# A change to a kernel

A Trainium2 kernel in raw Bass. Each change is traced through the code before it is run; then its result is given, and at the end why.

## The inputs

From the reference program:

~~~python
D_MODEL = 1024
BATCH = 1
SEQ = 256
DEPTH = 1
DEC_BATCH = 8
DEC_SEQ = 1
PAST_LEN = 1024
PAGE_SIZE = 128
CONV_WIDTH = D_MODEL // 4
CONV_K = 3
ATTN_HEAD_DIM = 64
ATTN_HEADS = (D_MODEL - CONV_WIDTH) // ATTN_HEAD_DIM
ATTN_WIDTH = ATTN_HEADS * ATTN_HEAD_DIM
D_MIX = CONV_WIDTH + ATTN_WIDTH
D_IN_PROJ = 3 * CONV_WIDTH + 3 * ATTN_WIDTH
DILATED_PATTERNS = ((128, 1), (512, 4), (2048, 16))
WINDOW_MAX = max(w for w, _ in DILATED_PATTERNS)
ATTN_SCALE = 1.0 / math.sqrt(ATTN_HEAD_DIM)
N_BUCKETS = 32
MAX_DISTANCE = WINDOW_MAX
MEM_TOKENS = 256
MEM_HEADS = 4
MEM_HEAD_DIM = D_MODEL // MEM_HEADS
MEM_WIDTH = MEM_HEADS * MEM_HEAD_DIM
MEM_SCALE = 1.0 / math.sqrt(MEM_HEAD_DIM)
N_EXPERTS = 32
TOP_K = 4
D_FF = D_MODEL
SWIGLU_LIMIT = 7.0
SWIGLU_ALPHA = 1.702
EXPERT_BLOCK = 128
LN_EPS = 1e-5
DEEPNORM_ALPHA = (2 * DEPTH) ** 0.25
DEEPNORM_BETA = (8 * DEPTH) ** -0.25
NEG_INF = -1e30
kernel_name = 'hymba_conv_dilated_attn_moe_decoder_step'
~~~

The reference program's inputs, by name, type and shape:

~~~text
x_prompt: float32 [1, 256, 1024]
x_sample: float32 [8, 1, 1024]
mem_prompt: float32 [1, 256, 1024]
cache_win_k: float32 [1, 8, 1024, 12, 64]
cache_win_v: float32 [1, 8, 1024, 12, 64]
state_conv: float32 [1, 8, 2, 256]
cache_mem_k: float32 [1, 8, 256, 4, 256]
cache_mem_v: float32 [1, 8, 256, 4, 256]
rel_bias_table: float32 [32, 12]
w_in: float32 [1, 1024, 3072]
w_conv: float32 [1, 3, 256]
w_out: float32 [1, 1024, 1024]
ln1_g: float32 [1, 1024]
ln1_b: float32 [1, 1024]
w_mem_q: float32 [1, 1024, 1024]
w_mem_k: float32 [1, 1024, 1024]
w_mem_v: float32 [1, 1024, 1024]
w_mem_o: float32 [1, 1024, 1024]
ln2_g: float32 [1, 1024]
ln2_b: float32 [1, 1024]
w_router: float32 [1, 1024, 32]
b_router: float32 [1, 32]
w_gate_up: float32 [1, 32, 1024, 2048]
b_gate_up: float32 [1, 32, 2048]
w_down: float32 [1, 32, 1024, 1024]
b_down: float32 [1, 32, 1024]
ln3_g: float32 [1, 1024]
ln3_b: float32 [1, 1024]
~~~

## The kernel

This version passes the check below. Parts that the changes do not touch are left out, as marked.

~~~python
import math
from contextlib import ExitStack
import numpy as np
import concourse.bass as bass
from concourse import mybir
F32 = mybir.dt.float32
BF16 = mybir.dt.bfloat16
F32R = mybir.dt.float32r
I32 = mybir.dt.int32
ALU = mybir.AluOpType
ACT = mybir.ActivationFunctionType
AX = mybir.AxisListType
P = 128
D = 1024
DC = D // P
NP_ = 256
NS = 8
T = NP_ + NS
TCH = [(0, P), (P, P), (2 * P, NS)]
CW = 256
H = 12
E = 64
AW = H * E
HP = H // 2
NPROJ = 3 * CW + 3 * AW
MH = 4
MT = 256
NX = 32
TOPK = 4
SLOTS = 64
EPS = 1e-5
ALPHA = 2 ** 0.25
PAST = 1024
PATTERNS = ((128, 1), (512, 4), (2048, 16))
# ... lines 35 to 41 stand in the diff
XSTART = 5
# ... lines 43 to 49 stand in the diff
    return sum(1 for w, s in PATTERNS if 0 <= d <= w and d % s == 0)
def bucket(d):
    half = 16
    if d < half:
# ... lines 54 to 84 left out
def stream():
    s = [("xp", 0)] + [("win", i) for i in range(4)] + [("mp", 0)] + [("win", i) for i in range(4, 12)]
    rows = lambda i: [("qb", i), ("wk", 2 * i), ("wk", 2 * i + 1)]
    s += rows(0) + [("wmv", 0)] + rows(1) + [("wmv", i) for i in range(1, 4)] + rows(2)
    s += [("wmk", i) for i in range(2)] + rows(3) + [("wmk", i) for i in range(2, 4)]
    s += [("wv", b) for b in range(NS)]
# ... lines 91 to 97 stand in the diff
NPRE = len(STREAM)
NATB = (4, 4, 6, 0, 2, 4, 6, 4)
KEYS_AT = (1, 2, 4, 5, 6, 7, 8, 10)
# ... lines 101 to 104 left out
def decoder_layer(nc, x_prompt, x_sample, mem_prompt, cache_win_k, cache_win_v, state_conv, cache_mem_k,
# ... lines 106 to 109 left out
    with ctx:
        def sem(name):
            return ctx.enter_context(nc.semaphore(name))
# ... lines 113 to 119 left out
        arena = ctx.enter_context(nc.sbuf_tensor("arena", [P, ARENA], F32))
# ... lines 121 to 125 left out
        ps = ctx.enter_context(nc.psum_tensor("ps", [P, 8, 512], F32))
        psf = ps[:, :, :].rearrange("p b n -> p (b n)")
# ... lines 128 to 149 left out
        ident = con("ident")
# ... lines 151 to 153 left out
        def tiny(n):
            a = cut[0]
            cut[0] += n
            assert cut[0] <= 700
            return small[:, a:a + n]
        a_xT = region(DC * T)
        xT = view(a_xT, DC, T)
        a_xh = region(3 * D)
        xh = view(a_xh, 3, D)
# ... lines 163 to 173 left out
        mixT = view(a_mix, DC, T)
        a_memT = region(DC * MT)
        memT = view(a_memT, DC, MT)
        memkT = view(a_memT, DC, MT)
        memk_nat = view(a_xh, 2, D)
# ... lines 179 to 208 left out
        gcol, bcol = ([par[:, 6 + DC * (2 * i + j):6 + DC * (2 * i + j) + DC] for i in range(2)] for j in range(2))
# ... lines 210 to 213 left out
        mv = tiny(6).rearrange("p (t n) -> p t n", t=3)
        rstd = tiny(6).rearrange("p (t n) -> p t n", t=3)
        tab = tiny(H)
        tab8 = tiny(NS * H)
        bsm = tiny(2 * H).rearrange("p (c h) -> p c h", c=2)
        brc = tiny(1)
        bself = tiny(1)
        warm = tiny(2)
# ... lines 222 to 227 stand in the diff
        one3 = tiny(NX)
        m0 = a_proj
        xTe = view(m0, DC, P)
# ... lines 231 to 265 left out
        s_g3 = sem("s_g3")
# ... lines 267 to 283 left out
        s_half = sem("s_half")
        s_dn = sem("s_dn")
        s_dn_out = sem("s_dn_out")
# ... lines 287 to 291 left out
        s_nat_out = sem("s_nat_out")
        s_nat_act = sem("s_nat_act")
# ... lines 294 to 299 stand in the diff
        s_mr = sem("s_mr")
        s_alpha = sem("s_alpha")
# ... lines 302 to 313 left out
        s_av_out = sem("s_av_out")
        s_kq = sem("s_kq")
        s_kr = sem("s_kr")
        s_mkT = sem("s_mkT")
        s_mkT_out = sem("s_mkT_out")
# ... lines 319 to 327 left out
        s_sat = sem("s_sat")
        s_sat_out = sem("s_sat_out")
        s_selfw = sem("s_selfw")
        s_selfd = sem("s_selfd")
        s_ln = sem("s_ln")
        s_var = sem("s_var")
        s_sq = sem("s_sq")
        s_xh = sem("s_xh")
        s_lt = sem("s_lt")
        s_lt_out = sem("s_lt_out")
# ... lines 338 to 381 left out
        def arrived(eng, key):
            n = AT[key]
            if key[0] in ("qb", "mqb"):
                if key[0] == "qb":
                    eng.wait_ge(s_spread[key[1]], 16)
                else:
                    eng.wait_ge(s_mq[key[1]], 16)
                return
            eng.wait_ge(landed[n % RING], landed_at(n))
        def slot(key):
            return ring[:, AT[key] % RING, :]
        def quarters(key):
            return slot(key).rearrange("p (k n) -> p k n", k=4)
# ... lines 395 to 399 left out
        def reader_done(eng, n):
            what, i = STREAM[n]
            if what == "xp":
                eng.wait_ge(s_xT, DC)
            elif what == "mp":
# ... lines 405 to 410 stand in the diff
                else:
                    per = 2 if what in ("wmv", "wmk") else 4
                    eng.wait_ge(s_dn, TILE0[what] + per * (i // 2 + 1))
            elif what == "qb":
                eng.wait_ge(s_kq, 2 * i + 2)
            elif what == "wk":
                eng.wait_ge(s_kr, i + 1)
            elif what == "mqb":
                eng.wait_ge(s_kr2, KEYS_IN_TURN.index(2 * i + 1) + 1)
            elif what == "mk":
                eng.wait_ge(s_kr2, KEYS_IN_TURN.index(i) + 1)
            else:
                eng.wait_ge(s_sav, i // 4 + 1 + (2 if what == "mv" else 0))
# ... lines 424 to 433 left out
        def item_arrived(eng, r, m):
            base = 0 if m % ESLOTS < 4 else LBASE[(NPRE + m % ESLOTS - 4) % RING]
            eng.wait_ge(expert_landed(m), 48 * r + (16 * (m // ESLOTS) + 16 + base))
# ... lines 437 to 452 left out
        def _(sp):
# ... lines 454 to 463 left out
            for n, (what, i) in enumerate(STREAM):
# ... lines 465 to 472 left out
                elif what in GROUP0:
                    w = {"win": w_in, "wmk": w_mem_k, "wmv": w_mem_v, "wout": w_out, "wmq": w_mem_q,
                         "wmo": w_mem_o}[what][0]
                    r0, c0 = 512 * (i % 2), 512 * (i // 2)
# ... lines 477 to 553 left out
        def _(pool):
# ... lines 555 to 587 left out
            pool.dma_start(scratch_q, qs_nat[0:NS, 0:AW]).then_inc(s_qscr, 16)
            pool.wait_ge(s_qscr, 16)
# ... lines 590 to 609 left out
            pool.wait_ge(s_dn_out, 32)
            pool.dma_start(mrows(o_mv), memv).then_inc(s_mst, 16)
            pool.dma_start(mrows(o_mk), memk_nat).then_inc(s_mst, 16)
            pool.wait_ge(s_nat_out, 5)
            pool.dma_start(scratch_mq, qs_nat[0:NS, :]).then_inc(s_qscr, 16)
            pool.wait_ge(s_qscr, 32)
            for i in MEM_PAIRS:
                spread("mqb", scratch_mq, D, i, s_mq[i])
            pool.wait_ge(s_kvst, 96)
            pool.dma_start(wr, w_router[0].rearrange("(c p) e -> p c e", p=P)).then_inc(s_late, 16)
            pool.wait_ge(s_dn, 56)
            pool.dma_start(g3[:, 0, :], ln3_g.broadcast_to((P, D))).then_inc(s_g3, 16)
            pool.dma_start(g3[:, 1, :], ln3_b.broadcast_to((P, D))).then_inc(s_g3, 16)
            pool.wait_ge(s_yz, 1)
            pool.dma_start(yb[0:NX], b_down[0].rearrange("e (h n) -> e h n", h=2)).then_inc(s_first, 16)
            for t in range(2):
                pool.wait_ge(s_x2b, t + 1)
# ... lines 627 to 633 stand in the diff
        @block.scalar
        def _(act):
            def x_high(c):
                act.wait_ge(s_xT, c + 1)
                nc.scalar.copy(x_hi[c], ps[:, XBANK[c], 0:T]).then_inc(s_xhi, 1)
            def dense_out(n, dst, width, scale=1.0):
                act.wait_ge(s_dn, n + 1)
                nc.scalar.activation(dst, ps[:, n % 4, 0:width], ACT.Copy, scale=scale).then_inc(s_dn_out, 1)
# ... lines 642 to 653 left out
            def bias_part(i):
                n, half = (2 * NX, NX, 3 * NX)[i // 2], i % 2
# ... lines 656 to 684 left out
            def av_out(h):
                act.wait_ge(s_av, h + 1)
                r = E * (h % 2)
                nc.scalar.copy(mixT[r:r + E, 2 + h // 2, 0:NP_], ps[r:r + E, 7, 0:NP_]).then_inc(s_av_out, 1)
# ... lines 689 to 702 left out
            def sample_exp(k, n, own_score):
# ... lines 704 to 706 left out
                if own_score:
                    nc.scalar.activation(es[0:n, 256:257], ssm[0:n, 0:1], ACT.Exp,
                                         bias=ssm[0:n, 2:3]).then_inc(s_sex, 1)
            def sample_av_out(k, width):
                for g in range(2):
                    act.wait_ge(s_sav, 2 * k + g + 1)
# ... lines 713 to 735 stand in the diff
            sample_exp(0, NS * H, True)
            sample_av_out(0, AW)
            nc.scalar.activation(warm[:, 0:1], con("ones")[:, 0:1], ACT.Sqrt)
# ... lines 739 to 742 left out
            nc.scalar.copy(xh[:, 0, :], psf[:, 3072:4096]).then_inc(s_mqs_out, 1)
            for n in range(40, 48):
                dense_out(n, mqT[:, n - 40, 0:NP_], NP_, 1.0 / 16)
            for h in range(H, H + MH + 2):
# ... lines 747 to 750 left out
                if h >= H + 2:
                    act.wait_ge(s_av, h - 1)
                    j = h - 2 - H
                    nc.scalar.copy(mixT[:, 2 * j:2 * j + 2, 0:NP_],
                                   ps[:, 7, :].rearrange("p (c n) -> p c n", c=2)).then_inc(s_av_out, 1)
# ... lines 756 to 759 left out
            for t, (_, n) in enumerate(TCH):
# ... lines 761 to 764 left out
                nc.scalar.copy(x3[:, t, 0, :] if t < 2 else xs3[0:n, :], psf[0:n, 512 * b:512 * b + D]).then_inc(
# ... lines 766 to 797 left out
        def _(dve):
            own = [0]
            def link(ins):
                own[0] += 1
                ins.then_inc(dve_own, 1)
                dve.wait_ge(dve_own, own[0])
# ... lines 804 to 833 left out
            def rows_out(k, dst, n, width):
                b = NATB[k]
                dve.wait_ge(s_nat, k + 1)
                nc.vector.tensor_copy(dst, psf[0:n, 512 * b:512 * b + width]).then_inc(s_nat_out, 1)
            def bias_rest(n, half, i):
                dve.wait_ge(s_bcut, i)
                cols = slice(D * half, D * half + D)
                nc.vector.tensor_tensor(bgu_f[0:n, cols], bgu_f[0:n, cols], bgu3[0:n, cols],
                                        ALU.subtract).then_inc(s_brest, 1)
# ... lines 843 to 848 left out
            for c in range(DC):
                dve.wait_ge(s_mT, c + 1)
                nc.vector.tensor_copy(memT[:, c, :], ps[:, 4 + c % 4, 0:MT]).then_inc(s_mT_out, 1)
# ... lines 852 to 855 left out
            low_parts(11, 12)
            link(nc.vector.tensor_tensor(one3[0:3 * NX, :], ident[0:3 * NX, 0:NX], ident[0:3 * NX, NX:2 * NX],
# ... lines 858 to 863 stand in the diff
            u = proj[:, GC0:GC0 + 2, :]
            link(nc.vector.tensor_tensor(u, u, proj[:, HH0:HH0 + 2, :], ALU.mult))
            low_parts(12, 13)
            nc.vector.tensor_copy(ur[:, :, 0:NS], u[:, :, NP_:T]).then_inc(s_conv, 1)
            nc.vector.tensor_copy(ur[:, :, NS:NS + 2], u[:, :, NP_ - 2:NP_]).then_inc(s_conv, 1)
# ... lines 869 to 884 left out
            def key_sums(kk, width, heads, b, n_products, done):
# ... lines 886 to 889 left out
                nc.vector.tensor_reduce(dst, src, AX.X, ALU.add).then_inc(done, 1)
# ... lines 891 to 901 left out
            nc.vector.tensor_copy(beforeb, con("before")).then_inc(s_low, 1)
# ... lines 903 to 910 left out
            def head_max(h):
# ... lines 912 to 917 left out
                for c, (a, z, w) in enumerate(((0, 128, 128), (128, 384, 0))):
                    nc.vector.tensor_tensor_reduce(lg[:, b, a:z], ps[:, 4 + b, a:z], bias_of(h)[:, w:256], 1.0, -3e38,
                                                   ALU.add, ALU.max, mx[:, b, c:c + 1]).then_inc(dve_own, 1)
                    own[0] += 1
                dve.wait_ge(dve_own, own[0])
                nc.vector.tensor_scalar(nm[:, b, :], mx[:, b, :], -1.0, None, ALU.mult).then_inc(s_nm, 1)
# ... lines 924 to 930 left out
            def key_scores(b):
                arrived(dve, ("mqb", b // 2))
                arrived(dve, ("mk", b))
                for c in range(2):
                    for h in range(MH):
                        k = halves(("mk", b))[:, c, MT * h:MT * h + MT]
                        q = slot(("mqb", b // 2))[:, (b % 2) * D + MT * h:(b % 2) * D + MT * h + MT]
                        to = (c * NS + b) * MH + h
                        ins = nc.vector.tensor_tensor_reduce(k, k, q, 1.0, 0.0, ALU.mult, ALU.add,
                                                             ssc[:, to:to + 1])
                ins.then_inc(s_kr2, 1)
            for step in range(H):
# ... lines 943 to 945 left out
                if step in KEYS_AT:
                    b = KEYS_AT.index(step)
# ... lines 948 to 956 stand in the diff
                    dve.wait_ge(s_selfw, 32)
                    link(nc.vector.tensor_tensor(sself[0:n, :], sself[0:n, :], bself[0:n, :], ALU.add))
                dve.wait_ge(s_sT, k + 1)
                link(nc.vector.tensor_reduce(ssm[0:n, 1:2], ps[0:n, 4, 0:256], AX.X, ALU.max))
                if k == 0:
                    link(nc.vector.tensor_copy(ssm[0:n, 0:1], sself[0:n, :]))
                    link(nc.vector.tensor_tensor(ssm[0:n, 1:2], ssm[0:n, 1:2], ssm[0:n, 0:1], ALU.max))
                nc.vector.tensor_scalar(ssm[0:n, 2:3], ssm[0:n, 1:2], -1.0, None, ALU.mult).then_inc(s_snm, 1)
                dve.wait_ge(s_sex, 2 if k == 0 else 3)
                if k == 0:
                    link(nc.vector.tensor_tensor(ssm[0:n, 3:4], ssm[0:n, 3:4], es[0:n, 256:257], ALU.add))
# ... lines 968 to 973 stand in the diff
                dve.wait_ge(s_spT, k + 1)
                if k == 0:
                    nc.vector.tensor_tensor(selfw[0:NS, 0:n], ps[0:NS, 6, 0:n], con("own")[0:NS, :],
                                            ALU.mult).then_inc(s_spT_out, 1)
                nc.vector.tensor_copy(pts[:, :, 0:n], ps[:, 5, 0:2 * n].rearrange("p (c n) -> p c n", c=2)).then_inc(
                    s_spT_out, 1)
            def sample_pick(k):
                for g in range(2):
                    dve.wait_ge(s_sat, 2 * k + g + 1)
                    base = 2048 + 1024 * g
                    c0 = NP_ + 4 * g
                    for c in range(HP if k == 0 else DC):
                        lanes = psf[:, base + P * c:base + P * c + P].rearrange("p (l h) -> p h l", l=4)
                        if k == 0:
                            for i in range(2):
                                r = E * i
                                nc.vector.tensor_copy(mixT[r:r + E, 2 + c, c0:c0 + 4],
# ... lines 991 to 1005 stand in the diff
                    if j == 0:
                        between()
                dve.wait_ge(dve_own, own[0])
                link(nc.vector.bn_aggr(mv[0:n, t, :], stats[0:n, t, :]))
# ... lines 1010 to 1016 stand in the diff
                                                   ALU.mult, ALU.mult).then_inc(s_mr, 1)
# ... lines 1018 to 1029 stand in the diff
                    n = TCH[t][1]
                    stats_of(2, i, t, LASTB[t])
                    if i:
                        nc.vector.scalar_tensor_tensor(
                            yo[0:n, t, :], psf[0:n, 512 * LASTB[t]:512 * LASTB[t] + D], mv[0:n, t, 0:1],
                            g3[0:n, 0, :], ALU.subtract, ALU.mult).then_inc(s_g3d, 1)
                    scale_of(2, i, t, i == 0)
                    if i:
# ... lines 1038 to 1054 stand in the diff
                s_nat_out, 1)
            for b in KEYS_IN_TURN[:KEYS_FIRST]:
                key_scores(b)
            def mem_head_max(h):
# ... lines 1059 to 1063 left out
                nc.vector.tensor_scalar(nm[:, b, :], mx[:, b, :], -1.0, None, ALU.mult).then_inc(s_nm, 1)
            mem_parts = ((0, 256), (256, 512))
            mem_head_max(H)
            for h in range(H, H + MH):
# ... lines 1068 to 1078 stand in the diff
                ins = nc.vector.memset(tl, 0.0)
                if tl is not yb:
                    own[0] += 1
# ... lines 1082 to 1085 left out
            nc.vector.tensor_scalar(lgTs[0:NX, :], ps[0:NX, 0, 0:T], brc[0:NX, :], None, ALU.add).then_inc(
# ... lines 1087 to 1103 left out
            for t in range(3):
                own[0] += 1
                nc.vector.tensor_tensor_scan(cum[:, t, :], con("ones")[:, 0:NX], eqm[:, t, :], left[:, t:t + 1],
                                             ALU.mult, ALU.add).then_inc(dve_own, 1)
# ... lines 1108 to 1212 left out
        def _(pe):
            mm = nc.tensor.matmul
            tp = nc.tensor.transpose
# ... lines 1216 to 1222 left out
            for c in range(DC):
# ... lines 1224 to 1229 left out
                tp(ps[:, b, NP_:T], xh[0:NS, 2, cols], ident[0:NS, 0:NS]).then_inc(s_xT, 1)
            def turn_memory():
# ... lines 1232 to 1234 left out
                for c in range(DC):
# ... lines 1236 to 1238 left out
                    tp(ps[:, 4 + c % 4, P:2 * P], m2_[:, 1, P * c:P * c + P], ident).then_inc(s_mT, 1)
            def small_turns():
# ... lines 1241 to 1249 left out
                for c in range(2):
                    tp(ps[:, 6, 16 * c:16 * c + 16], xh[0:2 * NS, 0, P * c:P * c + P], ident[0:2 * NS, 0:2 * NS])
                pe.wait_ge(s_par, 16 * 6)
                n_par = 6 + 4 * DC
                tp(ps[:, 6, 32:32 + n_par], par_rows[0:n_par, :], ident[0:n_par, 0:n_par]).then_inc(s_bt, 1)
# ... lines 1255 to 1261 stand in the diff
                n0 = TILE0[what] + count * (i // 2)
                for j in range(count):
                    n = n0 + j
                    if i % 2 == 0 and n >= 4:
                        pe.wait_ge(s_dn_out, n - 3)
                    out, lhs, rhs = tiles[j]
                    for k in range(4):
                        kk = 4 * (i % 2) + k
# ... lines 1270 to 1277 stand in the diff
                         lambda w, k, kk: x[:, kk, 0:width]) for j in range(4)]
            def token_rows(x):
# ... lines 1280 to 1282 left out
            def win_half(i):
                for p in (2 * i, 2 * i + 1):
                    pe.wait_ge(s_wlo, p + 1)
                    for j in range(4):
                        n = 4 * (i // 2) + j
                        if p % 4 == 0 and n >= 4:
                            pe.wait_ge(s_dn_out, n - 3)
# ... lines 1290 to 1296 left out
                        if p % 4 == 3:
                            ins.then_inc(s_dn, 1)
# ... lines 1299 to 1331 left out
            def scores(h):
# ... lines 1333 to 1338 left out
                mm(ps[:, b, P:3 * P], q[:, P:2 * P], k[:, 0:2 * P], start=True, stop=True).then_inc(s_sc, 1)
# ... lines 1340 to 1346 left out
            def values(h):
                pe.wait_ge(s_pt_out, h + 1)
                if h >= 1:
                    pe.wait_ge(s_av_out, h)
# ... lines 1351 to 1358 left out
            for step in range(H + 2):
# ... lines 1360 to 1363 left out
                if step >= 2:
                    values(step - 2)
# ... lines 1366 to 1393 stand in the diff
                if k == 0:
# ... lines 1395 to 1400 stand in the diff
                    for a in range(0, width, 512):
                        z = min(a + 512, width)
                        for t in terms:
                            for lane in range(4):
                                b = 4 * g + lane
                                if a == 0 and t == 0:
                                    arrived(pe, (vv, b))
                                out = psf[32 * lane:32 * lane + 32, 2048 + 1024 * g + a:2048 + 1024 * g + z]
                                if t < 2:
                                    w = pts[:, t, heads * b:heads * b + 32]
                                    v = halves((vv, b))[:, t, a:z]
                                else:
                                    w = selfw[0:NS, heads * b:heads * b + 32]
# ... lines 1414 to 1451 stand in the diff
                    arrived(pe, ("wmq", i))
                    w = quarters(("wmq", i))
                    for k in range(4):
                        ins = mm(ps[32 * k:32 * k + 32, 6 + i // 2, :], xT[:, 4 * (i % 2) + k, SROWS:SROWS + 32],
                                 w[:, k, :], start=(i % 2 == 0), stop=(i % 2 == 1), skip_group_check=True)
                ins.then_inc(s_mqs, 1)
            def sum_sample_queries():
                pe.wait_ge(s_mqs_out, 1)
                pe.wait_ge(s_pick, 1)
# ... lines 1461 to 1469 left out
            pe.wait_ge(s_dn_out, 48)
            for h in range(H, H + MH + 2):
# ... lines 1472 to 1482 left out
                if 1 <= j <= MH:
                    pe.wait_ge(s_pn, 2 * h)
                    pe.wait_ge(s_pt_out, h - 1)
                    for qc in range(2):
                        for mc in range(2):
# ... lines 1488 to 1493 stand in the diff
                    for ec in range(2):
                        c0 = MT * (j - 2) + P * ec
                        for mc in range(2):
# ... lines 1497 to 1506 stand in the diff
                ins = mm(ps[0:NX, 0, 0:T], wr[:, c, :], xT[:, c, :], start=(c == 0), stop=(c == 7))
            ins.then_inc(s_rt, 1)
            def x2_rows(t):
                (t0, n), b = TCH[t], (4, 6, 2)[t]
# ... lines 1511 to 1551 left out
            def gate_up(r, k, it):
                a = k % 2
                for c in range(-1, 8):
# ... lines 1555 to 1560 left out
                    for gu in range(2):
                        for j in range(2):
                            ins = mm(ps[64 * j:64 * j + 64, 6 * a + gu, :], x,
                                     w[:, D * gu + 512 * j:D * gu + 512 * j + 512], start=(c < 0), stop=(c == 7),
                                     skip_group_check=True)
# ... lines 1566 to 1582 left out
            def down(r, k):
                for i in range(4):
                    item_arrived(pe, r, ITEM_AT[k, 8 + i])
                    w = expert_slot(ITEM_AT[k, 8 + i]).rearrange("p (k n) -> p k n", k=2)
                    for kk in range(2):
                        m = 2 * i + kk
                        x = actT[:, m % 4, 64 * (m // 4):64 * (m // 4) + 64]
                        for j in range(2):
                            half = j if k % 2 == 0 else 1 - j
# ... lines 1592 to 1594 left out
            def scatter(it, c):
                half = c // 4
# ... lines 1597 to 1617 left out
            def sum_turned(t, half):
                t0, n = TCH[t]
                for c in range(4 * half, 4 * half + 4):
                    a = 512 * LASTB[t] + P * c
                    mm(psf[0:n, a:a + P], xT[:, c, t0:t0 + n], ident, start=(c % 4 == 0), stop=False,
                       skip_group_check=True)
# ... lines 1624 to 1653 left out
            for t in LORDER:
                t0, n = TCH[t]
# ... lines 1656 to 1683 left out
~~~

## The check

Each version is built for the chip and then run in the instruction-level simulator with its race detector on. The run must end, and the outputs must be finite and agree with the reference within bounds. A version can fail by a data race, a semaphore race, a deadlock, NaN or inf, wrong values, a read of memory that it has not written, or a refusal by the build. The simulator fills memory that was never written with NaN and refuses most reads of bytes that still belong to an earlier tile.

## Change 1, to the kernel above

~~~diff
--- before.py
+++ after.py
@@ -35,7 +35,7 @@
 NEG = -1e30
 RING = 12
 SHIFTS = 16
-ROWB = (4, 6, 0)
+ROWB = (4, 0)
 LASTB = (6, 2, 0)
 LORDER = (1, 0, 2)
 XBANK = (4, 5, 6, 7, 0, 1, 2, 3)
@@ -43,7 +43,7 @@
 BIAS_PARTS = (3, 5, 7, 9, 11, 13)
 MEM_PAIRS = (2, 0, 3, 1)
 KEYS_IN_TURN = (4, 5, 0, 1, 6, 7, 2, 3)
-KEYS_FIRST = 5
+KEYS_FIRST = 2
 SROWS = NP_ + NS - 32
 GB0, GC0, HH0, Q0, K0, V0 = 0, 2, 4, 6, 12, 18
 def reach(d):
@@ -91,7 +91,7 @@
     s += [("wout", i) for i in range(4)] + [("wmq", i) for i in range(4)]
     for i in MEM_PAIRS:
         s += [("mqb", i), ("mk", 2 * i), ("mk", 2 * i + 1)]
-    s += [("mv", b) for b in range(NS)] + [("wmo", i) for i in range(4)]
+    s += [("mv", b) for b in range(4)] + [("wmo", i) for i in range(4)] + [("mv", b) for b in range(4, NS)]
     return s
 STREAM = stream()
 AT = {key: n for n, key in enumerate(STREAM)}
@@ -222,6 +222,11 @@
         sself = tiny(1)
         dself = tiny(H)
         pick_s = tiny(NS)
+        mean_w = tiny(P)
+        squares_s = tab8[:, 0:DC * NS].rearrange("p (c n) -> p c n", c=DC)
+        sums_s = tab8[:, DC * NS:(DC + 2) * NS].rearrange("p (k n) -> p k n", k=2)
+        part_s = xh[:, 2, :]
+        x_s = xT[:, :, NP_:T]
         a_low = a_small + cut[0]
         tiny(P)
         beforeb, onesb = (arena[:, a_low + 64 * i:a_low + 64 * i + 64].bitcast(BF16) for i in range(2))
@@ -294,6 +299,17 @@
         s_qscr = sem("s_qscr")
         s_mq = [sem(f"s_mq{i}") for i in range(4)]
         s_kr2 = sem("s_kr2")
+        s_sd = sem("s_sd")
+        s_part = sem("s_part")
+        s_pk = sem("s_pk")
+        s_sx = sem("s_sx")
+        s_sm = sem("s_sm")
+        s_sx2 = sem("s_sx2")
+        s_sv = sem("s_sv")
+        s_sve = sem("s_sve")
+        s_svq = sem("s_svq")
+        s_xs = sem("s_xs")
+        s_mw = sem("s_mw")
         s_mqs = sem("s_mqs")
         s_mqs_out = sem("s_mqs_out")
         s_pick = sem("s_pick")
@@ -405,6 +421,8 @@
                 eng.wait_ge(s_mT, DC)
             elif what == "win":
                 piece_used(eng, 2 * i + 1)
+            elif what in ("wout", "wmo"):
+                eng.wait_ge(s_sd, 1 if what == "wout" else 2)
             elif what in GROUP0:
                 if i % 2 == 0:
                     eng.wait_ge(s_half, GROUP0[what] + i // 2 + 1 - GROUP0["wmv"])
@@ -627,7 +645,7 @@
                 nc.gpsimd.tensor_tensor(x3[:, t, 2, :], rest[:, t, :], x3[:, t, 1, :], ALU.subtract).then_inc(s_x3, 1)
             y1 = yo[:, LORDER[0], :]
             pool.wait_ge(s_g3, 32)
-            pool.wait_ge(s_xh, 7)
+            pool.wait_ge(s_xh, 5)
             nc.gpsimd.tensor_tensor(y1, y1, g3[:, 0, :], ALU.mult).then_inc(s_y1, 1)
             pool.wait_ge(s_y1, 1)
             nc.gpsimd.tensor_tensor(y1, y1, g3[:, 1, :], ALU.add).then_inc(s_y1, 1)
@@ -713,23 +731,26 @@
                     nc.scalar.copy(avs[:, g, 0:width], psf[:, 2048 + 1024 * g:2048 + 1024 * g + width]).then_inc(
                         s_sav_out, 1)
             def layer_norm(k):
-                for t, (_, n) in enumerate(TCH):
-                    act.wait_ge(s_var, 3 * k + t + 1)
-                    nc.scalar.activation(rstd[0:n, t, 0:1], rstd[0:n, t, 0:1], ACT.Sqrt).then_inc(s_sq, 1)
-                    act.wait_ge(s_mr, 3 * k + t + 1)
-                    nc.scalar.activation(xh[0:n, t, :], psf[0:n, 512 * ROWB[t]:512 * ROWB[t] + D], ACT.Identity,
-                                         bias=mv[0:n, t, 1:2], scale=rstd[0:n, t, 1:2]).then_inc(s_xh, 1)
+                for t in range(2):
+                    act.wait_ge(s_var, 2 * k + t + 1)
+                    nc.scalar.activation(rstd[:, t, 0:1], rstd[:, t, 0:1], ACT.Sqrt).then_inc(s_sq, 1)
+                    act.wait_ge(s_mr, 2 * k + t + 1)
+                    nc.scalar.activation(xh[:, t, :], psf[:, 512 * ROWB[t]:512 * ROWB[t] + D], ACT.Identity,
+                                         bias=mv[:, t, 1:2], scale=rstd[:, t, 1:2]).then_inc(s_xh, 1)
                 for c in range(0, DC, 2):
+                    if c == 6:
+                        act.wait_ge(s_sve, k + 1)
+                        nc.scalar.activation(sums_s[:, 0, :], sums_s[:, 0, :], ACT.Sqrt).then_inc(s_svq, 1)
                     act.wait_ge(s_lt, DC * k + c + 1)
-                    nc.scalar.activation(xT[:, c, :], ps[:, 2 + c % 4, 0:T], ACT.Identity, bias=bcol[k][:, c:c + 1],
-                                         scale=gcol[k][:, c:c + 1]).then_inc(s_lt_out, 1)
+                    nc.scalar.activation(xT[:, c, 0:NP_], ps[:, 2 + c % 4, 0:NP_], ACT.Identity,
+                                         bias=bcol[k][:, c:c + 1], scale=gcol[k][:, c:c + 1]).then_inc(s_lt_out, 1)
             def last_layer_norm():
                 for i, t in enumerate(LORDER):
                     n = TCH[t][1]
-                    act.wait_ge(s_var, 6 + i + 1)
+                    act.wait_ge(s_var, 4 + i + 1)
                     nc.scalar.activation(rstd[0:n, t, 0:1], rstd[0:n, t, 0:1], ACT.Sqrt).then_inc(s_sq, 1)
                     if i == 0:
-                        act.wait_ge(s_mr, 6 + 1)
+                        act.wait_ge(s_mr, 4 + 1)
                         nc.scalar.activation(yo[0:n, t, :], psf[0:n, 512 * LASTB[t]:512 * LASTB[t] + D],
                                              ACT.Identity, bias=mv[0:n, t, 1:2], scale=rstd[0:n, t, 1:2]).then_inc(
                                                  s_xh, 1)
@@ -858,6 +879,10 @@
                                          ALU.add))
             link(nc.vector.tensor_tensor(one3[0:3 * NX, :], one3[0:3 * NX, :], ident[0:3 * NX, 2 * NX:3 * NX],
                                          ALU.add))
+            nc.vector.memset(mean_w, 1.0 / D).then_inc(s_mw, 1)
+            link(nc.vector.tensor_tensor(pick_s, ident[:, 24:32], ident[:, 56:64], ALU.add))
+            link(nc.vector.tensor_tensor(pick_s, pick_s, ident[:, 88:96], ALU.add))
+            nc.vector.tensor_tensor(pick_s, pick_s, ident[:, 120:128], ALU.add).then_inc(s_pick, 1)
             dve.wait_ge(s_dn_out, 6)
             dve.wait_ge(s_par, 16 * 6)
             dve.wait_ge(s_bt_out, 5)
@@ -948,9 +973,6 @@
                     key_products(b)
                     key_sums("wk", AW, H, b, b + 1, s_kr)
                 head_norm(step, ((0, 128), (128, 384)))
-            for c in range(DC):
-                dve.wait_ge(s_mkT, c + 1)
-                nc.vector.tensor_copy(memkT[:, c, :], ps[:, 4 + c % 4, 0:MT]).then_inc(s_mkT_out, 1)
             def sample_softmax(k, heads):
                 n = NS * heads
                 if k == 0:
@@ -968,6 +990,8 @@
                 link(nc.vector.reciprocal(ssm[0:n, 4:5], ssm[0:n, 3:4]))
                 w = 257 if k == 0 else 256
                 nc.vector.tensor_scalar(es[0:n, 0:w], es[0:n, 0:w], ssm[0:n, 4:5], None, ALU.mult).then_inc(s_spn, 1)
+            def sample_turned(k, heads):
+                n = NS * heads
                 link(nc.vector.memset(pts, 0.0))
                 if k == 0:
                     link(nc.vector.memset(selfw, 0.0))
@@ -991,15 +1015,15 @@
                                                       lanes[r:r + E, 2 * c + i, :]).then_inc(s_sat_out, 1)
                         else:
                             nc.vector.tensor_copy(mixT[:, c, c0:c0 + 4], lanes[:, c // 2, :]).then_inc(s_sat_out, 1)
-            def residual(n0):
-                for n in range(n0, n0 + DC):
+            def residual(n0, a, z):
+                for n in range(n0 + a, n0 + z):
                     dve.wait_ge(s_dn, n + 1)
-                    x = xT[:, n - n0, :]
-                    nc.vector.scalar_tensor_tensor(x, x, ALPHA, ps[:, n % 4, 0:T], ALU.mult, ALU.add).then_inc(
+                    x = xT[:, n - n0, 0:NP_]
+                    nc.vector.scalar_tensor_tensor(x, x, ALPHA, ps[:, n % 4, 0:NP_], ALU.mult, ALU.add).then_inc(
                         s_dn_out, 1)
             def stats_of(k, i, t, bank, between=lambda: None):
                 n = TCH[t][1]
-                dve.wait_ge(s_ln, 3 * k + i + 1)
+                dve.wait_ge(s_ln, 2 * k + i + 1)
                 for j in range(2):
                     own[0] += 1
                     nc.vector.bn_stats(stats[0:n, t, 6 * j:6 * j + 6], ps[0:n, bank + j, :]).then_inc(dve_own, 1)
@@ -1010,7 +1034,7 @@
                 nc.vector.tensor_scalar(rstd[0:n, t, 0:1], mv[0:n, t, 1:2], EPS, None, ALU.add).then_inc(s_var, 1)
             def scale_of(k, i, t, shift):
                 n = TCH[t][1]
-                dve.wait_ge(s_sq, 3 * k + i + 1)
+                dve.wait_ge(s_sq, 2 * k + i + 1)
                 link(nc.vector.reciprocal(rstd[0:n, t, 1:2], rstd[0:n, t, 0:1]))
                 if shift:
                     nc.vector.scalar_tensor_tensor(mv[0:n, t, 1:2], mv[0:n, t, 0:1], -1.0, rstd[0:n, t, 1:2],
@@ -1018,12 +1042,42 @@
             def layer_norm(k):
                 stats_of(k, 0, 0, ROWB[0])
                 stats_of(k, 1, 1, ROWB[1], lambda: scale_of(k, 0, 0, True))
-                stats_of(k, 2, 2, ROWB[2], lambda: scale_of(k, 1, 1, True))
-                scale_of(k, 2, 2, True)
-                for c in range(1, DC, 2):
+                dve.wait_ge(s_sd, k + 1)
+                if k == 1:
+                    dve.wait_ge(s_qscr, 32)
+                for half in range(2):
+                    nc.vector.tensor_copy(part_s[:, 512 * half:512 * half + 512], ps[:, 6 + half, :]).then_inc(
+                        s_part, 1)
+                    if half == 0:
+                        scale_of(k, 1, 1, True)
+                def scaled_out(c):
                     dve.wait_ge(s_lt, DC * k + c + 1)
-                    nc.vector.tensor_scalar(xT[:, c, :], ps[:, 2 + c % 4, 0:T], gcol[k][:, c:c + 1],
+                    nc.vector.tensor_scalar(xT[:, c, 0:NP_], ps[:, 2 + c % 4, 0:NP_], gcol[k][:, c:c + 1],
                                             bcol[k][:, c:c + 1], ALU.mult, ALU.add).then_inc(s_lt_odd, 1)
+                tokens = lambda v: v.unsqueeze(1).broadcast_to((P, DC, NS))
+                channels = lambda v: v.unsqueeze(2).broadcast_to((P, DC, NS))
+                dve.wait_ge(s_pk, k + 1)
+                link(nc.vector.scalar_tensor_tensor(x_s, x_s, ALPHA,
+                                                    ps[:, 6, 0:DC * NS].rearrange("p (c n) -> p c n", c=DC),
+                                                    ALU.mult, ALU.add))
+                nc.vector.tensor_reduce(sums_s[:, 0, :], x_s.rearrange("p c n -> p n c"), AX.X, ALU.add).then_inc(
+                    s_sx, 1)
+                scaled_out(1)
+                dve.wait_ge(s_sm, k + 1)
+                link(nc.vector.tensor_tensor(x_s, x_s, tokens(ps[:, 6, 64:64 + NS]), ALU.subtract))
+                link(nc.vector.tensor_tensor(squares_s, x_s, x_s, ALU.mult))
+                nc.vector.tensor_reduce(sums_s[:, 1, :], squares_s.rearrange("p c n -> p n c"), AX.X,
+                                        ALU.add).then_inc(s_sx2, 1)
+                scaled_out(3)
+                dve.wait_ge(s_sv, k + 1)
+                nc.vector.tensor_scalar(sums_s[:, 0, :], ps[:, 6, 72:72 + NS], EPS, None, ALU.add).then_inc(s_sve, 1)
+                scaled_out(5)
+                dve.wait_ge(s_svq, k + 1)
+                link(nc.vector.reciprocal(sums_s[:, 0, :], sums_s[:, 0, :]))
+                link(nc.vector.tensor_tensor(x_s, x_s, tokens(sums_s[:, 0, :]), ALU.mult))
+                link(nc.vector.tensor_tensor(x_s, x_s, channels(gcol[k]), ALU.mult))
+                nc.vector.tensor_tensor(x_s, x_s, channels(bcol[k]), ALU.add).then_inc(s_xs, 1)
+                scaled_out(7)
             def last_layer_norm():
                 dve.wait_ge(s_g3, 32)
                 for i, t in enumerate(LORDER):
@@ -1038,17 +1092,22 @@
                         dve.wait_ge(s_g3d, i)
                         nc.vector.scalar_tensor_tensor(yo[0:n, t, :], yo[0:n, t, :], rstd[0:n, t, 1:2],
                                                        g3[0:n, 1, :], ALU.mult, ALU.add).then_inc(s_yo, 1)
+            def memory_keys(c0):
+                for c in range(c0, c0 + 4):
+                    dve.wait_ge(s_mkT, c + 1)
+                    nc.vector.tensor_copy(memkT[:, c, :], ps[:, 4 + c % 4, 0:MT]).then_inc(s_mkT_out, 1)
+            memory_keys(0)
             dve.wait_ge(s_kr, NS)
             sc4 = ssc[:, 0:2 * NS * H].rearrange("p (c b h) -> p c b h", c=2, b=NS)
             for c in range(2):
                 nc.vector.tensor_tensor(sc4[:, c], sc4[:, c], bsm[:, c, :].unsqueeze(1).broadcast_to((P, NS, H)),
                                         ALU.add).then_inc(s_ss, 1)
+            memory_keys(4)
             sample_softmax(0, H)
+            residual(32, 0, 4)
+            sample_turned(0, H)
             sample_pick(0)
-            link(nc.vector.tensor_tensor(pick_s, ident[:, 24:32], ident[:, 56:64], ALU.add))
-            link(nc.vector.tensor_tensor(pick_s, pick_s, ident[:, 88:96], ALU.add))
-            nc.vector.tensor_tensor(pick_s, pick_s, ident[:, 120:128], ALU.add).then_inc(s_pick, 1)
-            residual(32)
+            residual(32, 4, 8)
             layer_norm(0)
             dve.wait_ge(s_nat, 8)
             nc.vector.tensor_scalar(qs_nat[0:NS, :], psf[0:NS, 2048:2048 + D], 1.0 / 16, None, ALU.mult).then_inc(
@@ -1068,11 +1127,15 @@
                 head_norm(h, mem_parts)
                 if h + 1 < H + MH:
                     mem_head_max(h + 1)
-                if h > H:
-                    key_scores(KEYS_IN_TURN[KEYS_FIRST + h - H - 1])
+                key_scores(KEYS_IN_TURN[KEYS_FIRST + h - H])
+            for b in KEYS_IN_TURN[KEYS_FIRST + MH:]:
+                key_scores(b)
+            residual(48, 0, 2)
             sample_softmax(1, MH)
+            residual(48, 2, 4)
+            sample_turned(1, MH)
             sample_pick(1)
-            residual(48)
+            residual(48, 4, 8)
             layer_norm(1)
             dve.wait_ge(s_kvst, 96)
             for tl in (lgt, posm, gat, SelT, yb):
@@ -1255,7 +1318,7 @@
             def stay_awake(n, out):
                 for _ in range(n):
                     mm(out, ident, ident, start=True, stop=True)
-            def dense_half(what, i, tiles):
+            def dense_half(what, i, tiles, behind=None):
                 arrived(pe, (what, i))
                 w = quarters((what, i))
                 count = len(tiles)
@@ -1270,8 +1333,10 @@
                         ins = mm(out(n), lhs(w, k, kk), rhs(w, k, kk), start=(kk == 0), stop=(kk == 7))
                     if i % 2:
                         ins.then_inc(s_dn, 1)
-                if i % 2 == 0:
-                    ins.then_inc(s_half, 1)
+                    if i % 2 == 0 and j == count - 1:
+                        ins.then_inc(s_half, 1)
+                    if behind and j in behind:
+                        behind[j]()
             def columns(x, width=T):
                 return [(lambda n: ps[:, n % 4, 0:width],
                          lambda w, k, kk, j=j: w[:, k, P * j:P * j + P],
@@ -1366,28 +1431,28 @@
                 f = FILL.get(step)
                 if f is not None:
                     dense_half("wmv" if f < 4 else "wmk", f % 4, token_rows(memT))
-            pe.wait_ge(s_dn_out, 32)
-            for c in range(DC):
-                if c == 0:
-                    pe.wait_ge(s_av_out, H)
-                if c >= 4:
-                    pe.wait_ge(s_mkT_out, c - 3)
-                for m in range(2):
-                    ins = tp(ps[:, 4 + c % 4, P * m:P * m + P], memk_nat[:, m, P * c:P * c + P], ident)
-                ins.then_inc(s_mkT, 1)
-            def sample_attention(k, heads, vv, width):
+            def memory_keys(c0):
+                pe.wait_ge(s_dn_out, 32)
+                pe.wait_ge(s_av_out, H)
+                for c in range(c0, c0 + 4):
+                    if c >= 4:
+                        pe.wait_ge(s_mkT_out, c - 3)
+                    for m in range(2):
+                        ins = tp(ps[:, 4 + c % 4, P * m:P * m + P], memk_nat[:, m, P * c:P * c + P], ident)
+                    ins.then_inc(s_mkT, 1)
+            def scores_turned(k, heads):
                 n = NS * heads
                 if k == 0:
                     pe.wait_ge(s_mkT_out, DC)
                     pe.wait_ge(s_ss, 2)
                 else:
                     pe.wait_ge(s_av_out, H + MH)
-                    stay_awake(4, ps[:, 7, 0:P])
                     pe.wait_ge(s_kr2, NS)
                 for c in range(2):
                     ins = tp(ps[0:n, 4, P * c:P * c + P], ssc[:, n * c:n * c + n], ident)
                 ins.then_inc(s_sT, 1)
-                stay_awake(6, ps[:, 5, 0:P])
+            def sample_probs(k, heads):
+                n = NS * heads
                 pe.wait_ge(s_spn, k + 1)
                 for c in range(2):
                     ins = tp(ps[:, 5, n * c:n * c + n], es[0:n, P * c:P * c + P], ident[0:n, 0:n])
@@ -1395,6 +1460,7 @@
                     ins = mm(ps[0:NS, 6, 0:n], es[0:n, 256:257].broadcast_to((n, NS)), ident[0:n, 0:n],
                              start=True, stop=True)
                 ins.then_inc(s_spT, 1)
+            def sample_values(k, heads, vv, width):
                 pe.wait_ge(s_spT_out, 2 if k == 0 else 3)
                 for g in range(2):
                     terms = [0, 1, 2] if k == 0 else [0, 1]
@@ -1414,38 +1480,68 @@
                                     v = vs_nat[0:NS, a:z]
                                 ins = mm(out, w, v, start=(t == 0), stop=(t == terms[-1]))
                     ins.then_inc(s_sav, 1)
+            def sample_values_turned(k, width):
                 for g in range(2):
                     pe.wait_ge(s_sav_out, 2 * k + g + 1)
                     for c in range(width // P):
                         a = 2048 + 1024 * g + P * c
                         ins = tp(psf[:, a:a + P], avs[:, g, P * c:P * c + P], ident)
                     ins.then_inc(s_sat, 1)
-            sample_attention(0, H, "wv", AW)
-            pe.wait_ge(s_sat_out, 2 * H)
-            for i in range(4):
-                dense_half("wout", i, columns(mixT))
+            memory_keys(0)
+            out_columns = columns(mixT, NP_)
+            dense_half("wout", 0, out_columns)
+            memory_keys(4)
+            scores_turned(0, H)
+            dense_half("wout", 1, out_columns)
+            sample_probs(0, H)
+            sample_values(0, H, "wv", AW)
+            dense_half("wout", 2, out_columns)
+            sample_values_turned(0, AW)
+            dense_half("wout", 3, out_columns)
+            def sample_dense(k, what):
+                pe.wait_ge(s_sat_out, 2 * H + 2 * DC * k)
+                for i in range(4):
+                    w = quarters((what, i))
+                    for j in range(4):
+                        ins = mm(ps[32 * j:32 * j + 32, 6 + i // 2, :], mixT[:, 4 * (i % 2) + j, SROWS:SROWS + 32],
+                                 w[:, j, :], start=(i % 2 == 0), stop=(i % 2 == 1), skip_group_check=True)
+                ins.then_inc(s_sd, 1)
+            def sample_columns(k):
+                pe.wait_ge(s_part, 2 * k + 2)
+                pe.wait_ge(s_pick, 1)
+                for c in range(DC):
+                    ins = mm(ps[:, 6, NS * c:NS * c + NS], part_s[:, P * c:P * c + P], pick_s, start=True, stop=True)
+                ins.then_inc(s_pk, 1)
             def layer_norm(k):
                 pe.wait_ge(s_dn_out, 40 if k == 0 else 56)
-                for t, (t0, n) in enumerate(TCH):
+                for t in range(2):
                     b = ROWB[t]
                     for c in range(DC):
-                        ins = tp(psf[0:n, 512 * b + P * c:512 * b + P * c + P], xT[:, c, t0:t0 + n], ident)
+                        ins = tp(psf[:, 512 * b + P * c:512 * b + P * c + P], xT[:, c, P * t:P * t + P], ident)
                     ins.then_inc(s_ln, 1)
-                for t, (t0, n) in enumerate(TCH):
-                    pe.wait_ge(s_xh, 3 * k + t + 1)
+                sample_dense(k, "wout" if k == 0 else "wmo")
+                for t in range(2):
+                    pe.wait_ge(s_xh, 2 * k + t + 1)
                     for c in range(4):
-                        ins = tp(ps[:, 2 + c, t0:t0 + n], xh[0:n, t, P * c:P * c + P], ident[0:n, 0:n])
-                        if t == 2:
+                        ins = tp(ps[:, 2 + c, P * t:P * t + P], xh[:, t, P * c:P * c + P], ident)
+                        if t == 1:
                             ins.then_inc(s_lt, 1)
-                    if t < 2:
-                        stay_awake(4, ps[:, 2, 384:512])
+                    if t == 0:
+                        sample_columns(k)
+                pe.wait_ge(s_mw, 1)
+                pe.wait_ge(s_sx, k + 1)
+                mm(ps[:, 6, 64:64 + NS], mean_w, sums_s[:, 0, :], start=True, stop=True).then_inc(s_sm, 1)
                 for c in range(4, DC):
                     pe.wait_ge(s_lt_odd if c % 2 else s_lt_out, 4 * k + (c - 4) // 2 + 1)
-                    for t, (t0, n) in enumerate(TCH):
-                        ins = tp(ps[:, 2 + c % 4, t0:t0 + n], xh[0:n, t, P * c:P * c + P], ident[0:n, 0:n])
+                    for t in range(2):
+                        ins = tp(ps[:, 2 + c % 4, P * t:P * t + P], xh[:, t, P * c:P * c + P], ident)
                     ins.then_inc(s_lt, 1)
+                    if c == 5:
+                        pe.wait_ge(s_sx2, k + 1)
+                        mm(ps[:, 6, 72:72 + NS], mean_w, sums_s[:, 1, :], start=True, stop=True).then_inc(s_sv, 1)
                 pe.wait_ge(s_lt_out, 4 * k + 4)
                 pe.wait_ge(s_lt_odd, 4 * k + 4)
+                pe.wait_ge(s_xs, k + 1)
             layer_norm(0)
             def sample_queries():
                 for i in range(4):
@@ -1488,6 +1584,9 @@
                             ins = tp(ps[:, 6, MT * mc + P * qc:MT * mc + P * qc + P],
                                      lg[:, (h - 1) % 2, MT * qc + P * mc:MT * qc + P * mc + P], ident)
                     ins.then_inc(s_pt, 1)
+                if j == MH + 1:
+                    pe.wait_ge(s_av_out, H + 2)
+                    dense_half("wmo", 0, out_columns)
                 if j >= 2:
                     pe.wait_ge(s_pt_out, h - 1)
                     pe.wait_ge(s_av_out, h - 2)
@@ -1497,10 +1596,14 @@
                             ins = mm(ps[:, 7, NP_ * ec:NP_ * ec + NP_], memv[:, mc, c0:c0 + P],
                                      pt[:, h % 2, MT * mc:MT * mc + MT], start=(mc == 0), stop=(mc == 1))
                     ins.then_inc(s_av, 1)
-            sample_attention(1, MH, "mv", D)
-            pe.wait_ge(s_sat_out, 2 * H + 2 * DC)
-            for i in range(4):
-                dense_half("wmo", i, columns(mixT))
+            def after_scores():
+                sample_probs(1, MH)
+            def after_probs():
+                sample_values(1, MH, "mv", D)
+            pe.wait_ge(s_av_out, H + MH)
+            dense_half("wmo", 1, out_columns, {1: lambda: scores_turned(1, MH), 3: after_scores})
+            dense_half("wmo", 2, out_columns, {0: after_probs})
+            dense_half("wmo", 3, out_columns, {0: lambda: sample_values_turned(1, D)})
             layer_norm(1)
             pe.wait_ge(s_late, 16)
             for c in range(DC):
~~~

### Trace

1. Diff, in order.
   - `ROWB` becomes (4, 0), `KEYS_FIRST` 2, and the stream puts `wmo` between `mv` 0-3 and 4-7.
   - `mean_w` adds 128 columns to `small`; `squares_s` and `sums_s` alias `tab8`, `part_s` aliases `xh[:, 2]`, `x_s` is `xT[:, :, 256:264]`.
   - Eleven semaphores are new.
   - `reader_done` for `wout`/`wmo` waits on `s_sd`.
   - Pool waits `s_xh` 5.
   - ScalarE's layer norm handles two token blocks plus a Sqrt on `sums_s`.
   - DVE gets `mean_w`, early `pick_s`, split `residual`, `sample_turned`, `memory_keys` and a column-form norm for samples.
   - PE gets `behind` hooks, split attention, `sample_dense`, `sample_columns` and two mean matmuls.

2. Small space. `tab8` has 8*12 = 96 columns; squares take 0:64 and sums 64:80, inside it. `mean_w` adds 512 bytes per partition under `assert cut[0] <= 700`. The printed allocations, with `mean_w`, come to about 460; the others are left out, so the total cannot be formed.

3. Counts. Does a stale constant remain? Per norm, `s_ln`, `s_var`, `s_sq`, `s_mr` and `s_xh` now rise by 2, so the last norm starts at 4. Its waits are `2 * k + i + 1` = 5, 6, 7 for k=2, and `4 + i + 1`. `s_mr` is 4 + 1; Pool's `s_xh` 5 is 4 plus the first last-norm row. `s_lt` gives 4 at t==1 and 4 in the loop, 8 = DC. The counts agree.

4. Ring. Call the first `wout` W. Then `wmq` is W+4..7, the pairs W+8..19, `mv` 0-3 W+20..23, `wmo` W+24..27, `mv` 4-7 W+28..31. With RING 12, `wout` reuses wk6, wk7, wmk2, wmk3, all consumed without any new `wout` work. mk0 (W+12) reuses wout0 and waits `s_sd` 1, raised in `layer_norm(0)`; before that norm ends DVE scores nothing, and then keys 4 and 5 (W+9, W+10), which reuse wv slots freed by `s_sav`. So the cut to 2 matches the longer hold.

5. Can `wmo` fail to arrive? `wmo` 0..3 reuse mk0, mk1, mqb3, mk6, needing `s_kr2` 3, 4, 6, 5. DVE scores turns 2..5 at h=12..15, and 6, 7 after the loop. Head 15's scores come from an earlier PE step than the `j == MH + 1` fill, so nothing circles. `mv` 4-7 reuse mk7, mqb1, mk2, mk3, needing at most `s_kr2` 8, reached before `residual(48, 0, 2)`.

6. First output projection. PE: keys 0-3, wout 0, keys 4-7, scores, wout 1, probs, values, wout 2, turn, wout 3. DVE: keys 0-3, `s_ss`, keys 4-7, softmax, residual 32..35, `sample_turned`, pick, residual 36..39. Wout 0 waits `s_dn_out` 29..32, already met. `residual(32, 0, 4)` needs `s_dn` 33..36 from wout 1, which PE issues before waiting on `s_spn`. Wout 2 needs `s_dn_out` 33..36, and `s_spT_out` 2 comes after them in DVE order. Dense tiles stay in banks 0-3, key and sample work in 4-7, so an open group is not cleared. mixT's head columns are covered by `s_av_out` H.

7. Second projection. Wmo 0 reads mixT chunks 0..3, which are memory heads 0 and 1; `s_av_out` H+2 covers them. Wmo 1 follows `s_av_out` H+MH. Its hook at j=1 comes after `s_dn` 50, which `residual(48, 0, 2)` needs ahead of softmax. The hook at j=3 waits `s_spn`, which DVE raises before needing `s_dn` 51 and 52. In wmo 2, n=52 waits only 49; its hook then needs `s_spT_out` 3, past residual 2..3. Wmo 3's turn waits `s_sav_out`. No cycle appears.

8. `sample_dense`. It writes `ps[32j:32j+32, 6 + i//2, :]`, start at even i. The Trainium skill's PSUM page says start clears a bank per written 32-partition quadrant, so the four j groups do not clear one another; i=1 adds to i=0. Column 24+n of each 32-column slice is token 256+n, and `pick_s` selects rows 24, 56, 88, 120 onward. Rows 0-23 are finite prompt results times zero. Banks 6, 7 were last read by the pick, covered by `s_sat_out` 24 or 40. ROWB uses 4, 5, 0, 1, disjoint from them.

9. Slot reuse for that second read: no new `arrived` is needed since PE already waited in `dense_half`, and the refill waits `s_sd`, attached to the final read.

10. Sample norm. Bank 6: DVE copies both halves (`s_part` 2), PE writes columns 0:64, DVE reads and links, then `s_sx`; PE writes 64:72, DVE reads, then `s_sx2`; PE writes 72:80, and DVE reads after `s_sv`. DVE's `scaled_out` between them reads banks 3, 5, 3, 5. The Trainium skill's collision rule for one bank is met by these waits. Values: alpha x plus projection, mean by 1/1024, centered squares, EPS, Sqrt, reciprocal, gain, shift; correct.

11. Cycle check there. PE c=5 needs `scaled_out(1)`, which DVE runs after `s_sx`; PE then waits `s_sx2`, which needs `s_sm`, sent before c=4. PE c=7 needs `scaled_out(3)`, ahead of DVE's `s_sv` wait. `scaled_out(5)` needs `s_lt` 6, sent at c=5. ScalarE waits `s_sve` before c=6, and DVE raises it before 5. `s_svq` depends on no later column. All advance.

12. `part_s` ownership. The former writer of `xh[:, 2]` was ScalarE, 8 rows; now DVE writes all 128. `memk_nat` covers rows 0 and 1 only, and early PE reads of row 2 are long finished. The k==1 wait on `s_qscr` 32 covers a `qs_nat` reader. Whether another natural row lives there is left out. `sums_s` and `squares_s` follow the table use of `tab8`, whose readers are also left out.

13. Operand forms: `x_s` with one PSUM input per DVE instruction is legal, since the Vector rule allows one. Broadcast views feed reads only. `mean_w` and `pick_s` are guarded by `s_mw` and `s_pick`.

14. Weighing. The printed waits close every order followed. The riskiest new access is DVE's full-height write of `part_s`; the `s_sd` wait puts it after all earlier PE work, and `s_qscr` covers the second pass. What remains is the unseen column total and hidden aliases. The forecast is a pass.

Verdict before the run: it passes the check (chance of passing: 70 in 100).

### Result

The version failed with a data race.

~~~text
RaceCondition: Single-core race (core 0)
WRITE(arena) without proper synchronization with prior op WRITE(arena) which is DVE instruction #440, but this WRITE is only synchronized with DVE instructions through #439. The current op is SDMA packets on SWDGE queue 0 (qPoolDynamic) engines 0,1,2,3,4,5,6,7,8,9,10,11,12,13,14,15 (#49 on engine 0).
Prior Instruction I-2315 : DVE TensorCopy wait:S[s_sat]>=3 out=[dt.float32@arena_set+15777:[[19886, 128], [1, 4]]] in=[dt.float32@ps_set+2048:[[4096, 128], [32, 4]]]  update:S[s_sat_out]++1
Current Instruction I-1241 :  PL DMACopy out=[dt.float32@arena_set+15073:[[19886, 128], [1, 1024]]] in=[dt.float32@in_ln3_b_dram_set:[[0, 128], [1, 1024]]] queue=qPoolDynamic mode=Copy oob_is_err=True cce_op=AluOpType.bypass single_packet=False ant_dge_precooked=False  update:S[s_g3]+=16
~~~

## Trying a fix

The message sets Pool's DMA of `ln3_b` into `g3[:, 1, :]`, columns 15073 to 16096, against DVE #440, a four-column write at 15777 behind `s_sat` 3. That is `sample_pick(1)` writing `mixT[:, 0, 256:260]`, so `mixT` likely starts at 15521 and `g3` overlaps it. Pool waits only `pool.wait_ge(s_dn, 56)`. Formerly PE waited for all sample picks before `wmo`, so count 56 covered them and every read of `mixT`. The change narrows these products to `columns(mixT, NP_)` and moves the `s_sat_out` wait into `sample_dense`, after `s_dn` 56. Its reads of `mixT` are exposed too. Pool needs the end of those reads: `s_sd` 2 follows `s_sat_out` 40 and the last `wmo` product. No other printed wait has this slip.

~~~diff
--- before.py
+++ after.py
@@ -636,5 +636,5 @@
             pool.wait_ge(s_kvst, 96)
             pool.dma_start(wr, w_router[0].rearrange("(c p) e -> p c e", p=P)).then_inc(s_late, 16)
-            pool.wait_ge(s_dn, 56)
+            pool.wait_ge(s_sd, 2)
             pool.dma_start(g3[:, 0, :], ln3_g.broadcast_to((P, D))).then_inc(s_g3, 16)
             pool.dma_start(g3[:, 1, :], ln3_b.broadcast_to((P, D))).then_inc(s_g3, 16)
~~~

PE raises `s_sd` 2 after waiting for all 40 picks and after its final `mixT` read, and after everything `s_dn` 56 covered, so both `g3` loads follow each conflicting access. No printed step before that increment needs Pool's later work, so no cycle appears; the count never exceeds 2. The risk is a left-out wait on `s_dn` or `s_dn_out`, or an alias of `part_s` or `tab8`, that this race hid. A pass is more likely than not. Chance of passing: 72 in 100.

The patched version passed the check.

The run confirms the wait on `s_sd` 2; the patched version was not run on a chip. It is a cure: the `g3` loads now follow the sample picks and PE's last read of `mixT`. Their overlap with the sample picks and `sample_dense(1)` is given up; that overlap was the race. "Pool waits only" is too narrow: `pool.wait_ge(s_kvst, 96)` and others stand earlier, though none printed implies these picks.

## Why change 1 failed

The rule that decides is the message's own: an overlapping write must be ordered behind the earlier one. Before the change `pe.wait_ge(s_sat_out, 2 * H + 2 * DC)` ahead of `wmo` gave that order. Now `s_dn` 56 implies DVE's work only as far as the `pts` copy, through `s_spT_out` 3. On a chip (not run) the load can overwrite picked values before `sample_dense` reads them, or a pick can corrupt the beta row; the Trainium skill's architecture page calls unsynchronised access a real hazard.

The trace in hindsight. No numbered step visited Pool's `g3` loads. Step 1 lists for Pool only "`s_xh` 5", and step 3 checked counts without asking what an unchanged count still proves. Step 7 came nearest: "Wmo 3's turn waits `s_sav_out`". It looked for cycles and missed that nothing before `s_dn` 56 waits for `s_sat_out` 40 any more. Step 9 tied the refill of the weight slots to `s_sd`, but nobody asked the same of the memory under `mixT`. Step 14's "The printed waits close every order followed" left this order out, and its riskiest access, `part_s`, was not the one that failed.

The printed evidence was the removed wait, the later `mixT` read in `sample_dense`, and `pool.wait_ge(s_dn, 56)` standing directly before two writes. The placement of `g3` is not printed, but that wait suggests that the loads must follow the `wmo` product. The counts in step 3 and the waits in step 8 hold on a recount, and the patched version passed with them unchanged.

To carry over. When part of a product's input is moved out of it to be written and read later, list every engine that waits on the product's semaphore, unchanged lines included. Where such a wait guards the reuse of a buffer, check that it, or another wait before the reuse, still implies the moved writes and reads of that buffer.
